# A change to a kernel

A Trainium2 kernel in Tile. Each change is traced through the code before it is run; then its result is given, and at the end why.

## The inputs

From the reference program:

~~~python
D_MODEL = 1024
BATCH = 1
SEQ = 256
DEPTH = 1
HEAD_DIM = 64
W_BR = D_MODEL // 2
N_BRANCH = 3
H_A = W_BR // HEAD_DIM
MOBA_BLOCK = 256
MOBA_TOPK = 3
MOBA_QCHUNK = 32
DIL_PAIRS = ((128, 1), (512, 4), (2048, 16))
N_DIL = len(DIL_PAIRS)
H_B = W_BR // HEAD_DIM
DIL_QCHUNK = 64
H_C = W_BR // HEAD_DIM
KV_C = 2
SWA_WINDOW = 128
N_BUCKETS = 32
REL_MAX_DIST = 2048
H_TOT = H_A + N_DIL * H_B + H_C
OFF_A = 0
OFF_B = H_A
OFF_C = H_A + N_DIL * H_B
EPS = 1e-6
NEG_INF = -1e30
SPLIT_SIZES = ([W_BR] * 4
               + [N_DIL * W_BR] * 3 + [W_BR]
               + [W_BR, KV_C * HEAD_DIM, KV_C * HEAD_DIM, W_BR]
               + [N_BRANCH * D_MODEL])
C_IN = int(sum(SPLIT_SIZES))
SPLIT_POINTS = [int(v) for v in np.cumsum(SPLIT_SIZES)[:-1]]
D_MIX = D_MODEL
ATTN_HEADS = (D_MIX // 2) // HEAD_DIM
ATTN_DIM = ATTN_HEADS * HEAD_DIM
CONV_DIM = D_MIX - ATTN_DIM
CONV_K = 3
IDX_HEADS = 8
IDX_DIM = 64
IDX_SCALE = (IDX_DIM ** -0.5) * (IDX_HEADS ** -0.5)
def setup_inputs(seed=0):
    out = dict(first_inputs(seed))
    for name, value in second_inputs(seed + 1).items():
        if name != "x":
            out[name + "_2"] = value
    return out
def setup_inputs(seed=0):
    import zlib
    import numpy as np
    out = dict(_drawn_inputs(seed))
    spreads = {}
    factors = {'ln_g': 3.984,
     'qk_g': 5.259,
     'sinks': 56.136,
     'norm1_g_2': 8.825,
     'q_norm_g_2': 64.0,
     'k_norm_g_2': 64.0,
     'kidx_norm_g_2': 48.888,
     'norm2_g_2': 8.0,
     'w_router_2': 3.931,
     'router_bias_2': 8.0,
     'w1_2': 3.971,
     'w3_2': 3.718,
     'w2_2': 3.7,
     'ws1_2': 3.541,
     'ws3_2': 3.36,
     'ws2_2': 3.353}
    for name, (base, spread) in spreads.items():
        noise = np.random.default_rng([zlib.crc32(name.encode()), seed]).standard_normal(out[name].shape)
        drawn = base * np.exp(spread * noise) if base else spread * noise
        out[name] = __import__('jax').numpy.asarray(drawn.astype(out[name].dtype))
    for name, factor in factors.items():
        out[name] = (out[name] * factor).astype(out[name].dtype)
    return out
~~~

## The kernel

This version passes the check below. Parts that the changes do not touch are left out, as marked.

~~~python
import math
from contextlib import ExitStack
import numpy as np
import concourse.bacc as bacc
import concourse.bass as bass
import concourse.tile as tile
from concourse import mybir
from concourse.bass_utils import run_bass_kernel_spmd
F32 = mybir.dt.float32
F32R = mybir.dt.float32r
I32 = mybir.dt.int32
AF = mybir.ActivationFunctionType
OP = mybir.AluOpType
AX = mybir.AxisListType
PSUM = bass.MemoryType.PSUM
DRAM = bass.MemoryType.DRAM
S = 256
D = 1024
KD = 8
NE = 64
BIG = 1e30
EPS = 1e-6
NREL = 384
QA, KA, VA, GA = 0, 512, 1024, 1536
QB, KB, VB, GB = 2048, 3584, 5120, 6656
QC, KC, VC, GC = 7168, 7680, 7808, 7936
GT = 8448
# ... lines 28 to 31 left out
    def add(name, c, idx):
        names.append((name, c))
        cols.append(idx[256 * c:256 * c + 256])
# ... lines 35 to 59 left out
ADA_EXTRA = (12, 24, 36)
POOL_PART, ROPE_CI, REL_CI, ADA_CI = 1024, 40, 2, 0
ATTN_SM, ATTN_PT, ATTN_STEP, ATTN_PV, ATTN_PACE, PTS_BUFS = 1, 2, 2, 1, (1, 1, 1), 3
STOP = False
RAW_BC, L2_KIWI, TM_K = 6, 0, (4, 6)
ADA_LAG, ADA_SKIP = 3, ()
# ... lines 66 to 102 left out
CM = {}
# ... lines 104 to 108 left out
CMW = _o
NSLOT = 2048
NB = 96
S2_BUFS = 28
SP_BUFS = 6
VEC = {}
# ... lines 115 to 120 left out
VECW = _o
def pk(w):
    n, c = w.shape
    return np.ascontiguousarray(w.reshape(n // 128, 128, c).transpose(1, 0, 2))
def cols(v):
    return v.reshape(-1, 128).T
# ... lines 127 to 144 left out
    def w13(w1, w3):
        e = w1.shape[0]
        z = np.concatenate([w1, w3], 2)
        return np.ascontiguousarray(z.reshape(e, KD, 128, 512).transpose(0, 2, 1, 3)).reshape(e, 128, -1)
    def w2p(w):
        e = w.shape[0]
        return np.ascontiguousarray(w.reshape(e, 2, 128, 1024).transpose(0, 2, 1, 3)).reshape(e, 128, -1)
# ... lines 152 to 174 left out
class Build:
    def __init__(self, tc, a, out, dbg=None):
        self.tc, self.nc, self.a, self.out, self.dbg = tc, tc.nc, a, out, dbg or {}
        self.flip = 0
        self.turn = {}
    def rot(self, pool, shape, dt, tag, bufs):
        i = self.turn.get(tag, 0)
        self.turn[tag] = (i + 1) % bufs
        return pool.tile(shape, dt, tag=f"{tag}_{i}", name=tag, bufs=1)
    def debug(self, name, t, at=None):
        if name in self.dbg:
            d = self.dbg[name] if at is None else self.dbg[name][:, at]
            self.nc.sync.dma_start(d, t)
    def copy(self, out, in_):
        self.flip ^= 1
        if self.flip:
            self.nc.scalar.activation(out, in_, AF.Copy)
        else:
            self.nc.vector.tensor_copy(out, in_)
    def behind(self, instructions):
        es = ExitStack()
        for i in instructions:
            es.enter_context(self.tc.issue_after(i))
        return es
    def fetch(self, src):
        n = src.shape[-1]
        raw = self.rot(self.wp, [128, 2048], F32, "raw", 3)[:, 0:n]
        self.last_load = self.nc.sync.dma_start(raw, src).ins
        return raw
# ... lines 204 to 217 left out
    def prime(self):
        a = self.a
        self.todo = ([a["w_in"][i] for i in range(len(L1_NAMES))] + [a["w_branch"][m] for m in range(8)]
                     + [a["w_out"][m] for m in range(4)] + [a["w_in2"][i] for i in range(len(L2_NAMES))]
                     + [a["w_out2"][m] for m in range(4)]
                     + [a["ws13"][:, 0:2048], a["ws13"][:, 2048:4096], a["ws2"]])
        self.hold = ()
        self.pool_part = POOL_PART
        self.ready = []
    def ahead(self):
        if self.todo:
            self.ready.append(self.split(self.fetch(self.todo.pop(0))))
    def weight(self):
        if len(self.ready) < 2:
            self.ahead()
        return self.ready.pop(0)
    def rsqrt(self, src, n, mul, dst, e=None):
        nc = self.nc
        e = e or nc.vector
        v = self.tiny.tile([128, 16], F32, tag="rv", name="rv")[:, 0:n]
        y = self.tiny.tile([128, 16], F32, tag="ry", name="ry")[:, 0:n]
        t = self.tiny.tile([128, 16], F32, tag="rt", name="rt")[:, 0:n]
# ... lines 240 to 254 left out
    def pst(self, shape, tag):
        t = self.rot(self.ps, [128, 512], F32, tag, 2)
        n = int(np.prod(shape[1:]))
        v = t[0:shape[0], 0:n]
        if len(shape) == 3:
            v = v.rearrange("p (a b) -> p a b", a=shape[1])
        return v
    def cm(self, n):
        lo, hi = CM[n]
        return self.cmat[:, lo:hi]
    def vec(self, n):
        lo, hi = VEC[n]
        return self.vecs[:, lo:hi]
    def small(self, shape, dt, tag, bufs=1):
        return self.mo.tile(shape, dt, tag=tag, name=tag, bufs=bufs)
    def s2(self, name, dt=F32, shape=(128, 2, S)):
        return self.s2p.tile(list(shape), dt, tag="s2", name=name)
    def wk(self, shape, tag, bufs, dt=F32):
        return self.rot(self.work, shape, dt, tag, bufs)
    def ss_add(self, ss, m):
        nc = self.nc
        sq = self.s2("sqx")
        nc.scalar.activation(sq, self.x[:, 2 * m:2 * m + 2, :], AF.Square)
        nc.vector.tensor_tensor(sq[:, 0, :], sq[:, 0, :], sq[:, 1, :], OP.add)
        for qt in range(2):
            nc.tensor.matmul(ss[:, qt, :], sq[:, 0, 128 * qt:128 * qt + 128], self.ones2, start=m == 0 and qt == 0,
                             stop=m == 3, skip_group_check=True)
    def ss_bc(self, ss):
        nc = self.nc
        r = self.tiny.tile([128, 4], F32, tag="rr", name="rr")
        self.rsqrt(ss.rearrange("p a b -> p (a b)"), 4, 1.0 / D, r)
        bc = self.pst([128, S], "O")
        for qt in range(2):
            nc.tensor.matmul(bc[:, 128 * qt:128 * qt + 128], r[:, 2 * qt:2 * qt + 1].to_broadcast([128, 128]),
                             self.vec("ident"))
        return r, bc
    def mm3(self, out, lh, ll, rh, rl, start, stop):
        nc = self.nc
        nc.tensor.matmul(out, lh, rh, start=start, stop=False)
        nc.tensor.matmul(out, lh, rl, start=False, stop=False)
        self.last_mm = nc.tensor.matmul(out, ll, rh, start=False, stop=stop).ins
    def proj_fm(self, wH, wL, xs, order=range(KD), slot=None, tag="mm"):
        ps = self.pst([128, 2, S], tag)
        for t in range(2):
            for n, k in enumerate(order):
                c = k * 256 + 128 * t
                xH, xL = xs(k)
                self.mm3(ps[:, t, :], wH[:, c:c + 128], wL[:, c:c + 128], xH, xL, n == 0, n == KD - 1)
            if slot:
                slot()
        return ps
    def proj_tm(self, wH, wL, xs, slot=None):
        ps = self.pst([128, 2, S], "mm")
        for t in range(2):
            for k in range(KD):
                c = k * 256
                xH, xL = xs(k)
                ts = slice(128 * t, 128 * t + 128)
                self.mm3(ps[:, t, :], xH[:, ts], xL[:, ts], wH[:, c:c + 256], wL[:, c:c + 256], k == 0, k == KD - 1)
            if slot:
                slot()
        return ps
    def proj_tm0(self, wH, wL, xs, slot):
        nc = self.nc
        ps = self.pst([128, 2, S], "mm")
        for part in range(2):
# ... lines 321 to 336 left out
    def head_norm(self, ps, nh, e=None):
        nc = self.nc
        sq = self.wk([128, 2 * S], "sq", 2)[:, 0:2 * nh * 64]
        nc.scalar.activation(sq.rearrange("p (t f) -> p t f", t=2), ps, AF.Square)
        ss = self.tiny.tile([128, 8], F32, tag="hss", name="hss")[:, 0:2 * nh]
        nc.vector.tensor_reduce(ss, sq.rearrange("p (h d) -> p h d", d=64), AX.X, OP.add)
        r = self.tiny.tile([128, 8], F32, tag="hr", name="hr")[:, 0:2 * nh]
        self.rsqrt(ss, 2 * nh, 1.0 / 64, r, e)
        return r
    def to_fm(self, src, nj):
        nc = self.nc
        tp = self.pst([128, nj, S], "T")
        for j in range(nj):
            for t in range(2):
                nc.tensor.transpose(tp[:, j, 128 * t:128 * t + 128], src[:, t, 128 * j:128 * j + 128],
                                    self.vec("ident"))
        return tp
    def attn_init(self):
        self.agenda = {}
        self.now = 0
        self.units = []
    def slot(self):
        for f in self.agenda.pop(self.now, []):
            f()
        if self.units:
            self.units.pop(0)()
        self.now += 1
    def drain(self):
        while self.units or self.agenda:
            self.slot()
    def later(self, d, f):
        self.agenda.setdefault(self.now + d, []).append(f)
    def attn(self, groups, load_tb, sinks, done, pace=1):
        nc = self.nc
        G = len(groups)
# ... lines 372 to 374 left out
        def qk(g):
            q, k, v = groups[g]
            if g == 0:
                for half in range(2):
                    st["m", half] = self.tiny.tile([128, 2, 4], F32, tag="am", name="am", bufs=4)
                    st["s", half] = self.tiny.tile([128, 2, 4], F32, tag="as", name="as", bufs=4)
                    st["t", half] = self.tiny.tile([128, 4], F32, tag="at", name="at", bufs=4)
# ... lines 382 to 427 left out
        def pt(g):
            for half in range(2):
                p = st["sp", half, g]
                t = self.pst([128, 384], "T")
                nc.tensor.transpose(t[:, 128:256], p[:, 0:128], self.vec("ident"))
                nc.tensor.transpose(t[:, 256:384], p[:, 128:256], self.vec("ident"))
                nc.tensor.transpose(t[:, 0:128], p[:, 256:384], self.vec("ident"))
                st["pt", half, g] = self.wk([128, 384], "pts", PTS_BUFS)
                self.copy(st["pt", half, g], t)
# ... lines 437 to 451 left out
    def run(self):
        tc, nc, a = self.tc, self.nc, self.a
        with ExitStack() as es:
            ent = es.enter_context
            self.const = ent(tc.tile_pool(name="const", bufs=1))
            self.tiny = ent(tc.tile_pool(name="tiny", bufs=3))
            self.mo = ent(tc.tile_pool(name="mo", bufs=1))
            self.wp = ent(tc.tile_pool(name="wp", bufs=3))
            self.ps = ent(tc.tile_pool(name="ps", bufs=2, space=PSUM))
            self.dram = ent(tc.tile_pool(name="dram", bufs=1, space=DRAM))
            self.vecs = self.const.tile([128, VECW], F32, tag="vecs", name="vecs")
            nc.sync.dma_start(self.vecs, a["vec"])
            self.prime()
            self.x = self.const.tile([128, KD, S], F32, tag="x", name="x")
# ... lines 466 to 471 left out
            self.cmat = self.const.tile([128, CMW], F32, tag="cmat", name="cmat")
            self.ones2 = self.const.tile([128, 2], F32, tag="ones2", name="ones2")
            nc.vector.memset(self.ones2, 1.0)
            self.hH = self.const.tile([128, KD, S], F32R, tag="hH", name="hH")
            self.hL = self.const.tile([128, KD, S], F32R, tag="hL", name="hL")
            self.ada = self.const.tile([128, 48], F32, tag="ada", name="ada")
            with ExitStack() as es1:
                ent1 = es1.enter_context
                self.work = ent1(tc.tile_pool(name="work", bufs=2))
                self.s2p = ent1(tc.tile_pool(name="s2p", bufs=S2_BUFS))
# ... lines 482 to 486 left out
            with tc.tile_pool(name="moe", bufs=1, reuse_waits="tile") as self.mp:
                self.moe()
    def xs(self, k):
        return self.hH[:, k, :], self.hL[:, k, :]
# ... lines 491 to 503 left out
        def fin():
            ps = self.pst([128, 2], "T")
            nc.tensor.matmul(ps, raw[:, 0, :], self.ones2)
            nc.vector.tensor_tensor(self.ada[:, m:m + 1], ps[:, 0:1], self.vec("b_ada")[:, m:m + 1], OP.add)
        self.later(ADA_LAG, fin)
    def layer1(self):
# ... lines 510 to 519 left out
        rext = self.dram.tile([40, NREL], F32, tag="rext", name="rext")
# ... lines 521 to 525 left out
        def raw_half(h):
            for k in range(4 * h, 4 * h + 4):
                g = self.vec("ln_g")[:, k:k + 1]
                H, L = xsH[k // 2][:, k % 2, :], xsL[k // 2][:, k % 2, :]
                nc.scalar.activation(H, x[:, k, :], AF.Copy, scale=g)
                nc.vector.scalar_tensor_tensor(L, x[:, k, :], g, H, OP.mult, OP.subtract)
            p = slice(1024 * h, 1024 * h + 1024)
            nc.scalar.activation(hi[:, p], self.raw0[:, p], AF.Copy)
            nc.vector.tensor_tensor(lo[:, p], self.raw0[:, p], hi[:, p], OP.subtract)
        def proj_raw(ps, h, wH, wL):
            for part in range(2):
                for k in range(4 * h, 4 * h + 4):
                    w = slice(256 * k, 256 * k + 256)
                    H, L = xsH[k // 2][:, k % 2, :], xsL[k // 2][:, k % 2, :]
# ... lines 540 to 581 left out
        th = self.small([128, 8], F32, "silt")
# ... lines 583 to 589 left out
        def tb_load(row, step):
            t = self.wk([128, 2, 256], "tb", 3)
            r0 = rext[row:row + 1, :]
            nc.gpsimd.dma_start(t, bass.AP(r0.tensor, r0.offset, [[1, 128], [step * NREL, 2], [1, 256]]))
            return lambda half, qt: t[:, half, 0:256] if qt == 0 else t[:, half, 128:256]
        T = {}
        br = {}
        GI = {"qa": 0, "ka": 1, "qb": 2, "kb": 3, "qc": 4}
        def qk_chunk(name, c, ps, r1=None):
# ... lines 599 to 609 left out
            def fin():
                tp = self.to_fm(qn, 2)
                gi = GI[name[:2]]
                if isq:
                    nc.scalar.activation(dst.rearrange("p j (t f) -> p (j t) f", t=2),
                                         tp.rearrange("p j (t f) -> p (j t) f", t=2)[:, :, ::-1], AF.Copy,
                                         scale=gq[:, gi:gi + 1])
                else:
                    nc.scalar.activation(dst, tp, AF.Copy, scale=self.vec("qkg")[:, gi:gi + 1])
# ... lines 619 to 628 left out
            def fin():
                tp = self.to_fm(qn, 1)
                nc.scalar.activation(kv[:, 0:1, :], tp, AF.Copy, scale=self.vec("qkg")[:, 5:6])
# ... lines 632 to 659 left out
            def f(o):
                name, c = ("ga", "gb", "gc")[i], j // 2
                if (i, c) not in br:
                    br[i, c] = (self.s2("bH", F32R), self.s2("bL", F32R))
                bH, bL = br[i, c]
                t = self.wk([128, S], "hn", 4)
                nc.vector.tensor_tensor(t.rearrange("p (q f) -> p q f", q=2),
                                        o.rearrange("p (q f) -> p q f", q=2)[:, :, ::-1],
                                        T[name, c][:, j % 2, :].rearrange("p (q f) -> p q f", q=2), OP.mult)
                nc.scalar.activation(bH[:, j % 2, :], t, AF.Copy)
                nc.vector.tensor_tensor(bL[:, j % 2, :], t, bH[:, j % 2, :], OP.subtract)
# ... lines 671 to 762 left out
        cs = self.small([128, 2, 2, 8], F32, "rp_cs")
# ... lines 764 to 801 left out
    def rope_apply(self, qn, name, nh):
        nc = self.nc
        C, Sn = (z.unsqueeze(2).to_broadcast([128, 2, nh, 16]) for z in self.rope[name])
        sw = self.tiny.tile([128, 2, 4, 16], F32, tag="rsw", name="rsw", bufs=1)[:, :, 0:nh, :]
        for half in range(2):
            o = slice(8 * half, 8 * half + 8)
            w = slice(8 - 8 * half, 16 - 8 * half)
            nc.vector.tensor_tensor(sw[:, :, :, o], qn[:, :, :, w], Sn[:, :, :, o], OP.mult)
        q16 = qn[:, :, :, 0:16]
        nc.vector.tensor_tensor(q16, q16, C, OP.mult)
        nc.vector.tensor_tensor(q16, q16, sw, OP.add)
    def raw_start(self, g, ada0):
        nc = self.nc
        st = self.raw = {"ada0": ada0}
        sc = st["sc"] = self.tiny.tile([128, 8], F32, tag="nsc", name="nsc")
        nc.vector.scalar_tensor_tensor(sc, self.ada[:, ada0 + 8:ada0 + 16], 1.0, g, OP.add, OP.mult)
        b = self.ada[:, ada0:ada0 + 8]
        b2 = st["b2"] = self.tiny.tile([128, 8, 2], F32R, tag="nb2", name="nb2", bufs=1)
        nc.vector.tensor_copy(b2[:, :, 0], b)
        nc.vector.tensor_tensor(b2[:, :, 1], b, b2[:, :, 0], OP.subtract)
        st["H"], st["L"] = [], []
    def raw_split(self, m):
# ... lines 824 to 827 left out
        H = st["H"][m]
# ... lines 829 to 835 left out
    def raw_mm(self, ps, k, wH, wL):
        nc, st = self.nc, self.raw
        H, L = st["H"][k // 2][:, k % 2, :], st["L"][k // 4][:, k % 4, :]
        nc.tensor.matmul(ps, wH, H, start=k == 0, stop=False)
        nc.tensor.matmul(ps, wL, H, start=False, stop=False)
        nc.tensor.matmul(ps[:, 0:S], wH, L, start=False, stop=k == KD - 1)
    def raw_end(self, ps, dst, tag):
        nc, st = self.nc, self.raw
        b = self.tiny.tile([128, 1], F32, tag="rb" + tag, name="rb", bufs=1)
        nc.vector.tensor_reduce(b, ps[:, S:S + 2], AX.X, OP.add)
        nc.vector.tensor_tensor(dst, ps[:, 0:S], st["bc"], OP.mult)
        return b
# ... lines 848 to 866 left out
    def layer2(self):
        tc, nc, a = self.tc, self.nc, self.a
        x = self.x
        T = {}
# ... lines 871 to 909 left out
            def fin_ki():
                tp = self.to_fm(kn.rearrange("p t u d -> p t (u d)"), 1)
                nc.scalar.activation(ki, tp[:, 0, :], AF.Copy, scale=self.rgain["kin"])
            self.later(1, fin_ki)
        mix = {}
        def mixed(k, src):
            c = k // 2
            if c not in mix:
                mix[c] = (self.s2("mH", F32R), self.s2("mL", F32R))
            H, L = mix[c][0][:, k % 2, :], mix[c][1][:, k % 2, :]
            nc.scalar.activation(H, src, AF.Copy)
            nc.vector.tensor_tensor(L, src, H, OP.subtract)
# ... lines 922 to 959 left out
                def fin():
                    nc.scalar.activation(dst, self.to_fm(qn, 2), AF.Copy, scale=gain)
# ... lines 962 to 987 left out
        def select(n):
            if n == 0:
                nc.vector.tensor_tensor(score, score, self.cm("causal"), OP.subtract)
                self.debug("score", score)
            m8 = self.tiny.tile([128, 8], F32, tag="m8", name="m8")
            for r in range(4):
                lo, hi = ((0, 256), (256, 384))[n // 2]
                nc.vector.max(m8, score[:, lo:hi])
                nc.vector.match_replace(score[:, lo:hi], m8, score[:, lo:hi], -3.0e38)
            if n == 3:
                nc.vector.tensor_scalar(mask, score, -2.0e38, BIG, OP.is_gt, OP.mult)
                nc.vector.tensor_tensor(mask, mask, self.cm("causal"), OP.max)
        def heads(j):
            c, jj = j // 2, j % 2
            vs = lambda half: slice(128 * jj + 64 * half, 128 * jj + 64 * half + 64)
            mtb = lambda half, qt: mask[:, 0:256] if qt == 0 else mask[:, 256:384]
            self.attn([(T["q", c][:, jj, :], T["k", c][:, jj, :], lambda half, t: T["v", c][:, t, vs(half)])],
                      lambda g: mtb, (None, None), lambda o: mixed(4 + j, o))
# ... lines 1006 to 1061 left out
        def token_major(qt):
            if qt == 0:
                self.tmH = self.rot(self.wp, [128, 2048], F32R, "wh", 3).rearrange("p (t d) -> p t d", t=2)
                self.tmL = self.rot(self.wp, [128, 2048], F32R, "wl", 3).rearrange("p (t d) -> p t d", t=2)
            for kk in range(2):
                tp = self.pst([128, 512], "T")
                for k in range(4):
                    nc.tensor.transpose(tp[:, 128 * k:128 * k + 128],
                                        xf[2 * kk + k // 2][:, k % 2, 128 * qt:128 * qt + 128], self.vec("ident"))
                hs = slice(512 * kk, 512 * kk + 512)
                rq = r[:, 2 * qt:2 * qt + 1]
                nc.scalar.activation(self.tmH[:, qt, hs], tp, AF.Copy, scale=rq)
                nc.vector.scalar_tensor_tensor(self.tmL[:, qt, hs], tp, rq, self.tmH[:, qt, hs], OP.mult, OP.subtract)
        ab = self.shared_a({TM_K[qt]: lambda qt=qt: token_major(qt) for qt in range(2)})
        for g in range(2):
            u = self.s2("sha")
# ... lines 1078 to 1080 left out
    def router(self, ps, lrow, r):
        nc, a = self.nc, self.a
        rt = [self.s2("r"), self.s2("r"), self.s2("r", shape=(128, 512))]
        free = [r[:, t, s:s + 128].rearrange("p (a b) -> p a b", a=2) for r in rt[:2] for t in range(2) for s in (0, 128)]
        w = lambda n: free.pop()
        lg, sa, sb, sel, G = w("r_lg"), w("r_sa"), w("r_sb"), w("r_sel"), w("r_G")
        for qt in range(2):
# ... lines 1088 to 1096 left out
        nc.vector.tensor_tensor(sa, sa, sb, OP.add)
        rb = self.vec("rb").unsqueeze(1).to_broadcast([128, 2, NE])
        nc.vector.tensor_tensor(sb, sa, rb, OP.add)
        m8 = self.tiny.tile([128, 2, 8], F32, tag="rm8", name="rm8")
# ... lines 1101 to 1110 left out
        nc.vector.tensor_copy(cnt, cps[:, 0:2])
        rk = self.pst([128, 2, NE], "O")
        nc.tensor.matmul(rk[:, 0, :], lt, sel[:, 0, :])
        nc.tensor.matmul(rk[:, 1, :], self.ones2[:, 0:1].to_broadcast([128, 128]), sel[:, 0, :], start=True, stop=False)
        nc.tensor.matmul(rk[:, 1, :], lt, sel[:, 1, :], start=False, stop=True)
        rs = w("r_rs")
        nc.vector.scalar_tensor_tensor(rs, rk, 1.0, sel, OP.add, OP.mult)
        sb_ps = self.pst([128, NE], "O")
        nc.tensor.matmul(sb_ps, cnt[:, 0:1].to_broadcast([64, 128]), lt[0:64, 0:64])
        sg = w("r_sg")
# ... lines 1121 to 1125 left out
        self.sgT = self.small([64, S], F32R, "sgT")
        nc.scalar.activation(self.sgT, gps, AF.Copy)
        nb = self.small([64, 4], F32, "nb")
        nc.vector.tensor_scalar(nb[:, 0:1], cnt[:, 0:1], 0.5, None, OP.is_gt)
# ... lines 1130 to 1139 left out
        self.slots()
        self.places = [self.place(0)]
        io = self.cm("iota")[0:64, 0:NB]
        e1, e2 = rt[2][0:64, 0:NB], rt[2][0:64, 128:128 + NB]
        nc.vector.tensor_scalar(e1, io, st[:, 0:1], nb[:, 0:1], OP.is_equal, OP.mult)
        nc.vector.tensor_scalar(e2, io, st[:, 3:4], nb[:, 1:2], OP.is_equal, OP.mult)
        p2 = self.small([64, 4], F32, "p2")
        nc.vector.tensor_copy(p2[:, 0:1], self.cm("pcol")[0:64, :])
        nc.vector.tensor_copy(p2[:, 2:3], st[:, 1:2])
        nc.vector.tensor_scalar(p2[:, 3:4], st[:, 1:2], 128.0, None, OP.add)
        lps = self.pst([1, 2, NB], "O")
        nc.tensor.matmul(lps[:, 0, :], p2[:, 0:1], e1, start=True, stop=False)
        nc.tensor.matmul(lps[:, 0, :], p2[:, 0:1], e2, start=False, stop=True)
        nc.tensor.matmul(lps[:, 1, :], p2[:, 2:3], e1, start=True, stop=False)
        nc.tensor.matmul(lps[:, 1, :], p2[:, 3:4], e2, start=False, stop=True)
        self.elist = self.small([1, 2, NB], I32, "elist")
        nc.vector.tensor_copy(self.elist, lps)
        nps = self.pst([1, 2], "O")
        nc.tensor.matmul(nps, nb[:, 2:3], self.ones2[0:64, :])
# ... lines 1159 to 1161 left out
        den = self.tiny.tile([128, 2], F32, tag="rden", name="rden")
# ... lines 1163 to 1166 left out
        self.debug("G", G.rearrange("p a b -> p (a b)"))
        self.mtH = self.small([128, 2, NE + 2], F32R, "mtH")
        self.mtL = self.small([128, 2, NE + 2], F32R, "mtL")
        nc.vector.tensor_copy(self.mtH[:, :, 0:NE], G)
        nc.vector.tensor_tensor(self.mtL[:, :, 0:NE], G, self.mtH[:, :, 0:NE], OP.subtract)
        for qt in range(2):
            nc.vector.tensor_scalar(self.mtH[:, qt, NE:NE + 2], self.cm("pcol").to_broadcast([128, 2]), 128.0 * qt,
                                    None, OP.add)
            nc.vector.tensor_scalar(self.mtL[:, qt, NE:NE + 2], self.cm("pcol").to_broadcast([128, 2]), 0.0,
                                    None, OP.mult)
        self.EB = self.small([66, NB, 2], F32, "EB")
        nc.gpsimd.memset(self.EB[64:66], 0.0)
        nc.gpsimd.memset(self.EB[64:65, :, 1:2], 1.0)
        nc.gpsimd.memset(self.EB[0:64, :, 1:2], 0.0)
        nc.vector.tensor_tensor(self.EB[0:64, :, 0], e1, e2, OP.add)
    def slots(self):
        h = [t[:, 2 * i:2 * i + 2, :].rearrange("p a b -> p (a b)") for t in (self.hH, self.hL) for i in range(4)]
        self.E, self.yH, self.yL = h[0:2], h[2:4], h[4:6]
        self.one = h[6:8]
    def place(self, c):
        nc, st, iota = self.nc, self.st, self.cm("iota")
        se = self.small([64, 2], F32, f"se{c}")
        nc.vector.tensor_scalar(se, st[:, 1:3], -512.0 * c, None, OP.add)
        one, E = self.one[c % 2][0:64], self.E[c % 2][0:66]
        nc.vector.tensor_scalar(one, iota[0:64], se[:, 0:1], None, OP.is_ge)
        nc.vector.scalar_tensor_tensor(E[0:64], iota[0:64], se[:, 1:2], one, OP.is_lt, OP.mult)
        nc.vector.tensor_scalar(E[64:66], iota[64:66], -1.0, None, OP.is_ge)
        P = (self.yH, self.yL)[c % 2]
        for t in range(2):
            R = self.pst([128, 512], "O")
            nc.tensor.matmul(R, self.sgT[:, 128 * t:128 * t + 128], E[0:64])
            self.last_place = nc.vector.scalar_tensor_tensor(P[t], R, -512.0 * c, iota, OP.add, OP.is_equal).ins
        return E, P
    def shared_a(self, between):
        w = [self.weight(), self.weight()]
        ab = [[self.pst([128, S + 2], tag) for t in range(2)] for tag in ("mm", "S")]
        for k in range(KD):
            if k in between:
# ... lines 1205 to 1210 left out
        if KD in between:
            between[KD]()
        return ab
    def shared_b(self, ab):
        nc = self.nc
        hH, hL = self.s2("shH", F32R), self.s2("shL", F32R)
        for t in range(2):
            (ua, b0), (ub, b1) = ab[0][t], ab[1][t]
            th = self.wk([128, S], "hn", 4)
            nc.scalar.activation(ua, ua, AF.Identity, bias=b0)
            nc.scalar.activation(th, ua, AF.Tanh, scale=0.5)
            nc.vector.scalar_tensor_tensor(th, th, 1.0, ua, OP.add, OP.mult)
            nc.vector.scalar_tensor_tensor(th, ub, b1, th, OP.add, OP.mult)
            nc.scalar.activation(hH[:, t, :], th, AF.Copy, scale=0.5)
            nc.vector.scalar_tensor_tensor(hL[:, t, :], th, 0.5, hH[:, t, :], OP.mult, OP.subtract)
        wH, wL = self.weight()
        for m in range(4):
            ps = self.pst([128, 2, S], ("mm", "S")[m % 2])
            for t in range(2):
                d = 2 * m + t
# ... lines 1231 to 1233 left out
            for t in range(2):
                d = 2 * m + t
                nc.vector.scalar_tensor_tensor(self.x[:, d, :], ps[:, t, :], self.ada[:, 40 + d:41 + d],
                                               self.x[:, d, :], OP.mult, OP.add)
    def moe(self):
# ... lines 1239 to 1241 left out
        def tile(shape, dt, tag, bufs=1):
            return mp.tile(shape, dt, tag=tag, name=tag, bufs=bufs)
        XT = tile([128, KD, NSLOT + 128], F32, "XT")
        ME = tile([66, NSLOT + 128], F32, "ME")
        nc.gpsimd.memset(XT[:, :, NSLOT:], 0.0)
        nc.gpsimd.memset(ME[:, NSLOT:], 0.0)
        rawt = lambda: self.rot(self.wp, [128, 2048], F32, "raw", 3)
        wht = lambda: self.rot(self.wp, [128, 2048], F32R, "wh", 3)
        wlt = lambda: self.rot(self.wp, [128, 2048], F32R, "wl", 3)
        rw = [rawt(), rawt()]
        rv = rawt()
        rw2 = [rv[:, 0:1024], rv[:, 1024:2048]]
        def load_w(h, e, p):
            c = 2048 * h + 1024 * p
            nc.sync.dma_start(rw[h][:, 1024 * p:1024 * p + 1024],
                              a["w13"][bass.ds(e, 1), :, c:c + 1024].rearrange("a p n -> p (a n)"))
        def load_v(f, e):
            nc.sync.dma_start(rw2[f], a["w2"][bass.ds(e, 1), :, 1024 * f:1024 * f + 1024]
                              .rearrange("a p n -> p (a n)"))
        e0 = nc.sync.value_load(self.elist[0:1, 0, 0:1], min_val=0, max_val=NE - 1)
        for h in range(2):
            for p in range(2):
                load_w(h, e0, p)
        dst_tags = ("S", "S", "T", "T")
        p_ins = []
        for c in range(4):
            cs = slice(512 * c, 512 * c + 512)
            E, P = self.places[c]
            if c < 3:
                self.places.append(self.place(c + 1))
            if c == 0:
                p_ins.append(self.last_place)
            for k in range(KD + 1):
                dst = self.pst([128, 512], dst_tags[k % 4])
                for t in range(2):
                    if k < KD:
                        lH, lL = self.tmH[:, t, 128 * k:128 * k + 128], self.tmL[:, t, 128 * k:128 * k + 128]
                        o = dst
                    else:
                        lH, lL, o = self.mtH[:, t, :], self.mtL[:, t, :], dst[0:66]
                    nc.tensor.matmul(o, lH, P[t], start=t == 0, stop=False)
                    nc.tensor.matmul(o, lL, P[t], start=False, stop=t == 1)
                if k == KD:
                    nc.vector.tensor_tensor(ME[:, cs], dst[0:66], E, OP.mult)
                elif k % 2:
                    nc.vector.tensor_scalar(XT[:, k, cs], dst, self.ada[:, 24 + k:25 + k], None, OP.add)
                else:
                    nc.scalar.activation(XT[:, k, cs], dst, AF.Identity, bias=self.ada[:, 24 + k:25 + k])
        WH, WL = [wht(), wht()], [wlt(), wlt()]
        VH_, VL_ = (z.rearrange("p t d -> p (t d)") for z in (self.tmH, self.tmL))
        VH = [VH_[:, 1024 * f:1024 * f + 1024] for f in range(2)]
        VL = [VL_[:, 1024 * f:1024 * f + 1024] for f in range(2)]
        xH = [tile([128, 4, 128], F32R, f"xH{h}") for h in range(2)]
        xL = [tile([128, 4, 128], F32R, f"xL{h}") for h in range(2)]
        tH = tile([128, 2, 128], F32R, "tH")
        tL = tile([128, 2, 128], F32R, "tL")
        Q = tile([128, S], F32R, "Q")
        th = tile([128, S], F32, "th")
        ht = tile([128, S], F32, "ht")
        meta = tile([128, 2], F32, "meta")
        mslice = tile([66, 128], F32, "mslice")
        acc2 = [self.pst([128, 512], t) for t in ("S", "S", "T", "T")]
        acc = [acc2[d // 2][:, S * (d % 2):S * (d % 2) + S] for d in range(KD)]
        pa = self.pst([128, 512], "mm")
        py = [self.pst([128, 512], "mm"), self.pst([128, 512], "O")]
        pm = self.pst([128, 512], "O")
        half = lambda p: slice(1024 * p, 1024 * p + 1024)
        def split_wh(h, p):
            nc.scalar.activation(WH[h][:, half(p)], rw[h][:, half(p)], AF.Copy)
        def split_wl(h, p):
            nc.vector.tensor_tensor(WL[h][:, half(p)], rw[h][:, half(p)], WH[h][:, half(p)], OP.subtract)
        def split_vh(f):
            nc.scalar.activation(VH[f], rw2[f], AF.Copy)
        def split_vl(f):
            nc.gpsimd.tensor_tensor(VL[f], rw2[f], VH[f], OP.subtract)
        def xsrc(h, s):
            return XT[:, 4 * h:4 * h + 4, bass.ds(s, 128)]
        def split_xh(h, s):
            nc.vector.tensor_scalar(xH[h], xsrc(h, s), 1.0, None, OP.mult)
        def split_xl(h, s):
            nc.vector.tensor_tensor(xL[h], xsrc(h, s), xH[h], OP.subtract)
        def stage_a(h, part):
            for k in range(4):
                ws = slice(512 * k, 512 * k + 512)
                if part == 0:
                    nc.tensor.matmul(pa, xH[h][:, k, :], WH[h][:, ws], start=h == 0 and k == 0, stop=False)
                    nc.tensor.matmul(pa, xL[h][:, k, :], WH[h][:, ws], start=False, stop=False)
                else:
                    nc.tensor.matmul(pa, xH[h][:, k, :], WL[h][:, ws], start=False, stop=h == 1 and k == 3)
        def tanh():
            nc.scalar.activation(th, pa[:, 0:256], AF.Tanh, scale=0.5)
        def hidden1():
            nc.vector.scalar_tensor_tensor(th, th, 1.0, pa[:, 0:256], OP.add, OP.mult)
        def hidden2():
            nc.vector.scalar_tensor_tensor(ht, th, meta[:, 0:1], pa[:, 256:512], OP.mult, OP.mult)
        tsrc = py[1][:, 0:256].rearrange("p (a b) -> p a b", a=2)
        def stage_t():
            for f in range(2):
                nc.tensor.transpose(py[1][:, 128 * f:128 * f + 128], ht[:, 128 * f:128 * f + 128], self.vec("ident"))
        def split_th():
            nc.scalar.activation(tH, tsrc, AF.Copy)
        def split_tl():
            nc.vector.tensor_tensor(tL, tsrc, tH, OP.subtract)
        def stage_b(h):
            hs = slice(512 * h, 512 * h + 512)
            for f in range(2):
                nc.tensor.matmul(py[h], tH[:, f, :], VH[f][:, hs], start=f == 0, stop=False)
                nc.tensor.matmul(py[h], tL[:, f, :], VH[f][:, hs], start=False, stop=False)
            for f in range(2):
                nc.tensor.matmul(py[h], tH[:, f, :], VL[f][:, hs], start=False, stop=f == 1)
        def split_yh(h):
            nc.scalar.activation(yH[h], py[h], AF.Copy)
        def split_yl(h):
            nc.vector.tensor_tensor(yL[h], py[h], yH[h], OP.subtract)
        def stage_c(h):
            for d in range(4 * h, 4 * h + 4):
                ds = slice(128 * (d % 4), 128 * (d % 4) + 128)
                nc.tensor.matmul(acc[d], yH[h][:, ds], Q, start=False, stop=False, skip_group_check=True)
                nc.tensor.matmul(acc[d], yL[h][:, ds], Q, start=False, stop=True, skip_group_check=True)
        def meta_slice(s):
            nc.vector.tensor_scalar(mslice, ME[:, bass.ds(s, 128)], 1.0, None, OP.mult)
        def meta_mm(b):
            nc.tensor.matmul(pm[:, 0:2], mslice, self.EB[:, bass.ds(b, 1), :].rearrange("p a b -> p (a b)"))
        def meta_copy():
            nc.vector.tensor_copy(meta, pm[:, 0:2])
        def make_q():
            nc.vector.tensor_scalar(Q, iota[:, 0:S], meta[:, 1:2], None, OP.is_equal)
        yH, yL, zr = self.yH, self.yL, self.one[0]
        nc.vector.tensor_scalar(zr, iota, 0.0, None, OP.mult)
        for d2 in range(4):
            nc.tensor.matmul(acc2[d2], zr[:, 0:128], zr, start=True, stop=False, skip_group_check=True)
        nc.vector.memset(ht, 0.0)
        with self.behind(p_ins):
            for p in range(2):
                split_wh(0, p)
                split_wl(0, p)
        for h in range(2):
            split_xh(h, 0)
            split_xl(h, 0)
        meta_slice(0)
        meta_mm(0)
        nc.vector.memset(meta, 0.0)
        e1 = nc.sync.value_load(self.elist[0:1, 0, 1:2], min_val=0, max_val=NE - 1)
        for p in range(2):
            load_w(0, e1, p)
            split_wh(1, p)
        n = nc.values_load(self.ecnt[0:1, 0:1], min_val=0, max_val=NB - 2)
        with tc.For_i(0, n, 1, iteration_sync="reg_based") as iv:
            with tc.manual_schedule():
                e0, e1, e2 = (nc.sync.value_load(self.elist[0:1, 0, bass.ds(iv + i, 1)], min_val=0, max_val=NE - 1)
                              for i in range(3))
                load_v(0, e0)
                make_q()
                stage_t()
                stage_a(0, 0)
                split_th()
                split_wl(1, 0)
                stage_a(0, 1)
                split_tl()
                stage_b(0)
                stage_b(1)
                split_wl(1, 1)
                s1 = nc.vector.value_load(self.elist[0:1, 1, bass.ds(iv + 1, 1)], min_val=0, max_val=NSLOT)
                meta_copy()
                split_xh(0, s1)
                stage_a(1, 0)
                split_wh(0, 1)
                split_wh(0, 0)
                split_yh(0)
                split_wl(0, 1)
                meta_slice(s1)
                split_yl(0)
                split_vh(0)
                load_v(1, e0)
                stage_a(1, 1)
                stage_c(0)
                split_vl(0)
                split_xl(0, s1)
                load_w(1, e1, 0)
                split_yh(1)
                meta_mm(iv + 1)
                split_wl(0, 0)
                split_vh(1)
                split_vl(1)
                tanh()
                split_yl(1)
                split_xh(1, s1)
                load_w(1, e1, 1)
                split_wh(1, 0)
                hidden1()
                split_wh(1, 1)
                load_w(0, e2, 1)
                hidden2()
                load_w(0, e2, 0)
                split_xl(1, s1)
                stage_c(1)
        make_q()
# ... lines 1439 to 1446 left out
        for p in range(KD // 2):
            for d in (2 * p, 2 * p + 1):
                xd, gate = self.x[:, d, :], self.ada[:, 40 + d:41 + d]
                if d not in (1, 3, 5):
                    nc.vector.scalar_tensor_tensor(xd, acc[d], gate, xd, OP.mult, OP.add)
                else:
                    o = tile([128, S], F32, "o", 2)
                    nc.scalar.activation(o, acc[d], AF.Copy, scale=gate)
                    nc.gpsimd.tensor_tensor(xd, o, xd, OP.add)
            nc.sync.dma_start(self.out[:, 2 * S * p:2 * S * p + 2 * S],
                              self.x[:, 2 * p:2 * p + 2, :].rearrange("p a b -> p (a b)"))
def build(nc, packed, dbg_shapes=None):
    aps = {k: nc.dram_tensor(k, v.shape, mybir.dt.from_np(v.dtype), kind="ExternalInput").ap()
           for k, v in packed.items()}
    out = nc.dram_tensor("out", (128, KD * S), F32, kind="ExternalOutput").ap()
    dbg = {k: nc.dram_tensor("dbg_" + k, s, F32, kind="ExternalOutput").ap() for k, s in (dbg_shapes or {}).items()}
    with tile.TileContext(nc) as tc:
        Build(tc, aps, out, dbg).run()
def kernel(**inputs):
    packed = pack_inputs(inputs)
    nc = bacc.Bacc("TRN2", target_bir_lowering=False, num_devices=1)
    build(nc, packed)
    r = run_bass_kernel_spmd(nc, [packed], core_ids=[0])
    o = np.asarray(r.results[0]["out"]).reshape(128, KD, S).transpose(2, 1, 0).reshape(1, S, D)
    return np.ascontiguousarray(o)
~~~

## The check

Each version is built for the chip and then run in the instruction-level simulator with its race detector on. The run must end, and the outputs must be finite and agree with the reference within bounds. A version can fail by a data race, a semaphore race, a deadlock, NaN or inf, wrong values, a read of memory that it has not written, or a refusal by the build. The simulator fills memory that was never written with NaN and refuses most reads of bytes that still belong to an earlier tile. Tile gives a tile its slot at its first write; tiles of one tag take their slots in the order in which the code first writes them, while other ready work may be reordered; a deadlock over slots is found when the kernel is built. The race detector takes semaphore waits and drains, with what follows from them, as order. Queue order serves between TensorE's matmuls and transposes, except in the row-tile case below; on another engine it does not order a compute instruction's write after an earlier compute instruction's read, whatever the distance. It also counts as data races, when nothing orders them, two engines on one PSUM bank and 32-partition quadrant, reads included; two matmuls from different row tiles of one tiling mode into one bank and quadrant; and two Pool instructions in which different Q7 cores both read or both write the same 16 partitions, the cores being counted from each operand's start partition. A wait on an engine's compute instruction covers its earlier compute instructions. Most reads of SBUF or PSUM bytes last written under another tensor's name are refused, padding included.

## Change 1, to the kernel above

~~~diff
--- before.py
+++ after.py
@@ -1262,35 +1262,9 @@
         for h in range(2):
             for p in range(2):
                 load_w(h, e0, p)
-        dst_tags = ("S", "S", "T", "T")
-        p_ins = []
-        for c in range(4):
-            cs = slice(512 * c, 512 * c + 512)
-            E, P = self.places[c]
-            if c < 3:
-                self.places.append(self.place(c + 1))
-            if c == 0:
-                p_ins.append(self.last_place)
-            for k in range(KD + 1):
-                dst = self.pst([128, 512], dst_tags[k % 4])
-                for t in range(2):
-                    if k < KD:
-                        lH, lL = self.tmH[:, t, 128 * k:128 * k + 128], self.tmL[:, t, 128 * k:128 * k + 128]
-                        o = dst
-                    else:
-                        lH, lL, o = self.mtH[:, t, :], self.mtL[:, t, :], dst[0:66]
-                    nc.tensor.matmul(o, lH, P[t], start=t == 0, stop=False)
-                    nc.tensor.matmul(o, lL, P[t], start=False, stop=t == 1)
-                if k == KD:
-                    nc.vector.tensor_tensor(ME[:, cs], dst[0:66], E, OP.mult)
-                elif k % 2:
-                    nc.vector.tensor_scalar(XT[:, k, cs], dst, self.ada[:, 24 + k:25 + k], None, OP.add)
-                else:
-                    nc.scalar.activation(XT[:, k, cs], dst, AF.Identity, bias=self.ada[:, 24 + k:25 + k])
         WH, WL = [wht(), wht()], [wlt(), wlt()]
-        VH_, VL_ = (z.rearrange("p t d -> p (t d)") for z in (self.tmH, self.tmL))
-        VH = [VH_[:, 1024 * f:1024 * f + 1024] for f in range(2)]
-        VL = [VL_[:, 1024 * f:1024 * f + 1024] for f in range(2)]
+        VH = [tile([128, 1024], F32R, "VH0"), self.tmH[:, 0, :]]
+        VL = [tile([128, 1024], F32R, "VL0"), self.tmL[:, 0, :]]
         xH = [tile([128, 4, 128], F32R, f"xH{h}") for h in range(2)]
         xL = [tile([128, 4, 128], F32R, f"xL{h}") for h in range(2)]
         tH = tile([128, 2, 128], F32R, "tH")
@@ -1300,11 +1274,10 @@
         ht = tile([128, S], F32, "ht")
         meta = tile([128, 2], F32, "meta")
         mslice = tile([66, 128], F32, "mslice")
-        acc2 = [self.pst([128, 512], t) for t in ("S", "S", "T", "T")]
-        acc = [acc2[d // 2][:, S * (d % 2):S * (d % 2) + S] for d in range(KD)]
         pa = self.pst([128, 512], "mm")
-        py = [self.pst([128, 512], "mm"), self.pst([128, 512], "O")]
-        pm = self.pst([128, 512], "O")
+        py = [self.pst([128, 512], "mm")]
+        pm = []
+        yH, yL = self.yH, self.yL
         half = lambda p: slice(1024 * p, 1024 * p + 1024)
         def split_wh(h, p):
             nc.scalar.activation(WH[h][:, half(p)], rw[h][:, half(p)], AF.Copy)
@@ -1334,14 +1307,14 @@
             nc.vector.scalar_tensor_tensor(th, th, 1.0, pa[:, 0:256], OP.add, OP.mult)
         def hidden2():
             nc.vector.scalar_tensor_tensor(ht, th, meta[:, 0:1], pa[:, 256:512], OP.mult, OP.mult)
-        tsrc = py[1][:, 0:256].rearrange("p (a b) -> p a b", a=2)
+        tsrc = lambda: py[1][:, 0:256].rearrange("p (a b) -> p a b", a=2)
         def stage_t():
             for f in range(2):
                 nc.tensor.transpose(py[1][:, 128 * f:128 * f + 128], ht[:, 128 * f:128 * f + 128], self.vec("ident"))
         def split_th():
-            nc.scalar.activation(tH, tsrc, AF.Copy)
+            nc.scalar.activation(tH, tsrc(), AF.Copy)
         def split_tl():
-            nc.vector.tensor_tensor(tL, tsrc, tH, OP.subtract)
+            nc.vector.tensor_tensor(tL, tsrc(), tH, OP.subtract)
         def stage_b(h):
             hs = slice(512 * h, 512 * h + 512)
             for f in range(2):
@@ -1361,32 +1334,91 @@
         def meta_slice(s):
             nc.vector.tensor_scalar(mslice, ME[:, bass.ds(s, 128)], 1.0, None, OP.mult)
         def meta_mm(b):
-            nc.tensor.matmul(pm[:, 0:2], mslice, self.EB[:, bass.ds(b, 1), :].rearrange("p a b -> p (a b)"))
+            nc.tensor.matmul(pm[-1][:, 0:2], mslice, self.EB[:, bass.ds(b, 1), :].rearrange("p a b -> p (a b)"))
         def meta_copy():
-            nc.vector.tensor_copy(meta, pm[:, 0:2])
+            nc.vector.tensor_copy(meta, pm[-1][:, 0:2])
         def make_q():
             nc.vector.tensor_scalar(Q, iota[:, 0:S], meta[:, 1:2], None, OP.is_equal)
-        yH, yL, zr = self.yH, self.yL, self.one[0]
+        def first_block():
+            with self.behind(p_ins):
+                for h in range(2):
+                    for p in range(2):
+                        split_wh(h, p)
+                        split_wl(h, p)
+                for h in range(2):
+                    split_xh(h, 0)
+                    split_xl(h, 0)
+            load_v(0, e0)
+            load_v(1, e0)
+            for h in range(2):
+                for p in range(2):
+                    load_w(h, e1, p)
+            meta_slice(0)
+            pm.append(self.pst([128, 512], "O"))
+            meta_mm(0)
+            meta_copy()
+        def first_hidden():
+            for h in range(2):
+                for part in range(2):
+                    stage_a(h, part)
+            tanh()
+            hidden1()
+            hidden2()
+            split_vh(0)
+            split_vl(0)
+        def second_block():
+            for p in range(2):
+                split_wh(0, p)
+                split_wl(0, p)
+            for p in range(2):
+                split_wh(1, p)
+                load_w(0, e2, p)
+            for h in range(2):
+                split_xh(h, s1)
+                split_xl(h, s1)
+            meta_slice(s1)
+            py.append(self.pst([128, 512], "O"))
+            pm.append(self.pst([128, 512], "O"))
+            meta_mm(1)
+        e1, e2 = (nc.sync.value_load(self.elist[0:1, 0, i:i + 1], min_val=0, max_val=NE - 1) for i in (1, 2))
+        s1 = nc.vector.value_load(self.elist[0:1, 1, 1:2], min_val=0, max_val=384)
+        dst_tags = ("S", "S", "T", "T")
+        p_ins = []
+        for c in range(4):
+            cs = slice(512 * c, 512 * c + 512)
+            E, P = self.places[c]
+            if c < 3:
+                self.places.append(self.place(c + 1))
+            if c == 0:
+                p_ins.append(self.last_place)
+            for k in range(KD + 1):
+                dst = self.pst([128, 512], dst_tags[k % 4])
+                for t in range(2):
+                    if k < KD:
+                        lH, lL = self.tmH[:, t, 128 * k:128 * k + 128], self.tmL[:, t, 128 * k:128 * k + 128]
+                        o = dst
+                    else:
+                        lH, lL, o = self.mtH[:, t, :], self.mtL[:, t, :], dst[0:66]
+                    nc.tensor.matmul(o, lH, P[t], start=t == 0, stop=False)
+                    nc.tensor.matmul(o, lL, P[t], start=False, stop=t == 1)
+                if k == KD:
+                    nc.vector.tensor_tensor(ME[:, cs], dst[0:66], E, OP.mult)
+                elif k % 2:
+                    nc.vector.tensor_scalar(XT[:, k, cs], dst, self.ada[:, 24 + k:25 + k], None, OP.add)
+                else:
+                    nc.scalar.activation(XT[:, k, cs], dst, AF.Identity, bias=self.ada[:, 24 + k:25 + k])
+            if c < 3:
+                (first_block, first_hidden, second_block)[c]()
+        acc2 = [self.pst([128, 512], t) for t in ("S", "S", "T", "T")]
+        acc = [acc2[d // 2][:, S * (d % 2):S * (d % 2) + S] for d in range(KD)]
+        split_vh(1)
+        nc.vector.tensor_tensor(VL[1], rw2[1], VH[1], OP.subtract)
+        zr = self.one[0]
         nc.vector.tensor_scalar(zr, iota, 0.0, None, OP.mult)
         for d2 in range(4):
             nc.tensor.matmul(acc2[d2], zr[:, 0:128], zr, start=True, stop=False, skip_group_check=True)
-        nc.vector.memset(ht, 0.0)
-        with self.behind(p_ins):
-            for p in range(2):
-                split_wh(0, p)
-                split_wl(0, p)
-        for h in range(2):
-            split_xh(h, 0)
-            split_xl(h, 0)
-        meta_slice(0)
-        meta_mm(0)
-        nc.vector.memset(meta, 0.0)
-        e1 = nc.sync.value_load(self.elist[0:1, 0, 1:2], min_val=0, max_val=NE - 1)
-        for p in range(2):
-            load_w(0, e1, p)
-            split_wh(1, p)
         n = nc.values_load(self.ecnt[0:1, 0:1], min_val=0, max_val=NB - 2)
-        with tc.For_i(0, n, 1, iteration_sync="reg_based") as iv:
+        with tc.For_i(1, n, 1, iteration_sync="reg_based") as iv:
             with tc.manual_schedule():
                 e0, e1, e2 = (nc.sync.value_load(self.elist[0:1, 0, bass.ds(iv + i, 1)], min_val=0, max_val=NE - 1)
                               for i in range(3))
@@ -1450,7 +1482,7 @@
                 if d not in (1, 3, 5):
                     nc.vector.scalar_tensor_tensor(xd, acc[d], gate, xd, OP.mult, OP.add)
                 else:
-                    o = tile([128, S], F32, "o", 2)
+                    o = (th, ht)[p % 2]
                     nc.scalar.activation(o, acc[d], AF.Copy, scale=gate)
                     nc.gpsimd.tensor_tensor(xd, o, xd, OP.add)
             nc.sync.dma_start(self.out[:, 2 * S * p:2 * S * p + 2 * S],
~~~

### Trace

1. The hunks in diff order.
- The four-chunk placement loop moves down, past the helper definitions.
- `VH[0]`/`VL[0]` become new moe tiles `VH0`/`VL0`. `VH[1]`/`VL[1]` become `self.tmH[:, 0, :]` and `self.tmL[:, 0, :]`.
- `acc2` moves after the placement loop. `py` starts with one "mm" tile, `pm` starts empty, and `yH, yL` are bound earlier.
- `tsrc` becomes a lambda. `meta_mm` and `meta_copy` use `pm[-1]`.
- `first_block`, `first_hidden` and `second_block` are new and run after chunks 0, 1 and 2. `e1`, `e2` and `s1` are loaded before them.
- `split_vh(1)` and a VectorE subtraction into `VL[1]` are added after the chunks. The memsets of `ht` and `meta` go.
- `For_i(0, n)` becomes `For_i(1, n)`.
- The final `o` reuses `th` or `ht`.

2. Space. `VH0` and `VL0` add 4096 bytes each and the two `o` tiles give back 2048, a growth of 6144 per partition. Printed large tiles after the change: x, hH and hL 24576; raw, wh and wl 9 × 8192 = 73728; XT 8 × 2176 × 4 = 69632; ME 8704; VH0/VL0 8192; xH/xL 8192; tH/tL 2048; Q/th/ht 3072; mslice 512. That is 198656, plus a small `meta`. The Trainium skill's SBUF page gives about 208 KiB usable, 212992 bytes, leaving about 14 KB for vecs, cmat, mo and tiny. Their widths (`VECW`, `CMW`) are partly left out, so the total cannot be formed. This stays a residual risk.

3. Does the state at iv = 1 match what the loop expects? An iteration finishes block iv−1 (`make_q`, `stage_t`, `stage_b`, `stage_c`) and computes the hidden values of block iv. On entry at 1 it needs:
- `ht`, `VH`, `VL` and `meta` of block 0;
- `pm` with block 1's meta;
- `xH`/`xL`, `WH[0]`, `WL[0]`, `WH[1]` of block 1;
- `rw[1]` of block 1 and `rw[0]` of block 2.

4. Weights against that list. `first_block` splits both halves of `rw[0]` and `rw[1]` holding e0, then loads e1 into both. `second_block` splits `rw[0]` into `WH[0]` and `WL[0]`, splits `rw[1]` into `WH[1]`, and loads e2 into `rw[0]`. `rw[1]` keeps block 1, which `split_wl(1, 0)` and `split_wl(1, 1)` read in the loop. Every item matches. In a middle trip, iv = 5, `load_w(1, e1, ·)` fetches block 6 and `load_w(0, e2, ·)` block 7, the same shape. In the last trip iv = n−1, at most 93, so the index iv+2 reaches 95 < NB = 96.

5. Meta. `meta_mm(0)` writes pm[0] and `meta_copy` fills all of `meta` (mslice is [66,128], so 128 output rows). `hidden2` uses column 0; at iv = 1 `make_q` uses column 1 of block 0. Then `meta_copy` takes pm[-1], by then the second tile, written by `meta_mm(1)`. Closed; the removed memset is not needed.

6. Hidden of block 0. `first_hidden` runs `stage_a` as (0,0), (0,1), (1,0), (1,1): start falls on the first matmul and stop on the last. `pa` is one "mm" bank with no other group, so the `has_written` clearing in the Trainium skill's PSUM page harms nothing. `hidden2` writes all [128,256] of `ht` before the transposes in the loop, so the removed memset of `ht` leaves nothing unwritten.

7. Could the early reads of XT or ME meet unwritten columns? Block 0 reads columns 0..127 after chunk 0 has written 0..511. `s1` has bound 384, so the window ends by 512, inside chunk 0. Is the bound true? `place` gives each expert the slots from st[:,1] up to st[:,2], and 2048 slots for 256 tokens suggests packed ranges. The second list entry would then start after the first expert, at most 256, or at 128 as its second block. The lines forming `st` are left out; the printed ones put the start within 384. `s1` is loaded on VectorE and used only in VectorE reads.

8. `VH[1]` overlays tmH row 0, which placement matmuls still read for t = 0. Is it written too early? `split_vh(1)` and the `VL[1]` subtraction stand after the c = 3 loop, so Tile orders them after those reads. `first_hidden` writes only `VH[0]`/`VL[0]`, the new tiles. `rw2[1]` holds e0 from `first_block`, and the loop's `load_v(1, e0)` for block 1 follows in the code. Operands are SBUF with partition start 0; VectorE and GpSimd are both allowed them.

9. "O" slots. The sequence is place(1) two, pm[0] one, place(2) two, place(3) two, py[1], pm[1]. Does place(2) wait on pm[0] in a cycle? pm[0] needs mslice, which needs ME chunk 0, which needs place(0) only; its reader `meta_copy` needs no later place. place(2) is used by chunk 2. No cycle. py[1] and pm[1] alternate in the rotation, so they get different banks, and no later place asks for O. py[1] is first written by `stage_t`, before any read of it.

10. The other banks. Each chunk takes five S and four T tiles. `acc2` asks for two S and two T after chunk 3, so each waits for that chunk's evacuation. "mm" is held by `pa` and py[0] and used by no placement matmul. Eight banks in all.

11. Aliases of hH and hL. Even chunks' P is yH and odd chunks' P is yL. The new functions touch neither, because `stage_c` and `split_yh` first run in the loop. `zr = self.one[0]` was last written in place(2), and its write follows place(3), which uses one[1]. Closed by the order in the code.

12. Closures and ordering edges. `e0`, `e1`, `e2`, `s1` and `p_ins` are bound before the first call and rebound only in the loop, after the last call. `p_ins` holds place(1)'s last VectorE instruction, which does not depend on `first_block`, so the edge makes no cycle.

13. The tail. d = 1 uses `th`, d = 3 `ht`, d = 5 `th` again. The ScalarE write for d = 5 follows GpSimd's read for d = 1 on the same tile, which Tile tracks. Both are F32 [128,256]. The left-out tail at 1439 to 1446 is not guessed at; the helpers keep their names and arguments.

14. Weighing. No race, slot cycle, unwritten read or wrong block index appears. The riskiest new access is the XT window at `s1` while later chunks are still being written; `max_val=384` and chunk 0's 512 columns close it. What remains is the space total and the unseen `st` lines. The forecast is a pass.

Verdict before the run: it passes the check (chance of passing: 84 in 100).

### Result

The version passed the check.

## Why change 1 passed

A near version deadlocked:

~~~text
DeadlockException: Deadlock detected!
Tile O_7723 (needed by I-7724, InstMatmult from kernel.py::1197) is waiting for a slot of tag 'O_1' of pool 'ps' (bufs=1); all of that tag's slots are held by O_7601.
Tile S_7844 (needed by I-7845, InstMatmult from kernel.py::1399) is waiting for a slot of tag 'S_0' of pool 'ps' (bufs=1); all of that tag's slots are held by S_7820.
Tile S_7850 (needed by I-7851, InstMatmult from kernel.py::1399) is waiting for a slot of tag 'S_1' of pool 'ps' (bufs=1); all of that tag's slots are held by S_7826.
[cut]
~~~

From that version to this one:

~~~diff
--- before.py
+++ after.py
@@ -1276,6 +1276,6 @@
         mslice = tile([66, 128], F32, "mslice")
         pa = self.pst([128, 512], "mm")
-        py = [self.pst([128, 512], "mm"), self.pst([128, 512], "O")]
-        pm = self.pst([128, 512], "O")
+        py = [self.pst([128, 512], "mm")]
+        pm = []
         yH, yL = self.yH, self.yL
         half = lambda p: slice(1024 * p, 1024 * p + 1024)
@@ -1308,12 +1308,12 @@
         def hidden2():
             nc.vector.scalar_tensor_tensor(ht, th, meta[:, 0:1], pa[:, 256:512], OP.mult, OP.mult)
-        tsrc = py[1][:, 0:256].rearrange("p (a b) -> p a b", a=2)
+        tsrc = lambda: py[1][:, 0:256].rearrange("p (a b) -> p a b", a=2)
         def stage_t():
             for f in range(2):
                 nc.tensor.transpose(py[1][:, 128 * f:128 * f + 128], ht[:, 128 * f:128 * f + 128], self.vec("ident"))
         def split_th():
-            nc.scalar.activation(tH, tsrc, AF.Copy)
+            nc.scalar.activation(tH, tsrc(), AF.Copy)
         def split_tl():
-            nc.vector.tensor_tensor(tL, tsrc, tH, OP.subtract)
+            nc.vector.tensor_tensor(tL, tsrc(), tH, OP.subtract)
         def stage_b(h):
             hs = slice(512 * h, 512 * h + 512)
@@ -1335,7 +1335,7 @@
             nc.vector.tensor_scalar(mslice, ME[:, bass.ds(s, 128)], 1.0, None, OP.mult)
         def meta_mm(b):
-            nc.tensor.matmul(pm[:, 0:2], mslice, self.EB[:, bass.ds(b, 1), :].rearrange("p a b -> p (a b)"))
+            nc.tensor.matmul(pm[-1][:, 0:2], mslice, self.EB[:, bass.ds(b, 1), :].rearrange("p a b -> p (a b)"))
         def meta_copy():
-            nc.vector.tensor_copy(meta, pm[:, 0:2])
+            nc.vector.tensor_copy(meta, pm[-1][:, 0:2])
         def make_q():
             nc.vector.tensor_scalar(Q, iota[:, 0:S], meta[:, 1:2], None, OP.is_equal)
@@ -1355,4 +1355,5 @@
                     load_w(h, e1, p)
             meta_slice(0)
+            pm.append(self.pst([128, 512], "O"))
             meta_mm(0)
             meta_copy()
@@ -1377,4 +1378,6 @@
                 split_xl(h, s1)
             meta_slice(s1)
+            py.append(self.pst([128, 512], "O"))
+            pm.append(self.pst([128, 512], "O"))
             meta_mm(1)
         e1, e2 = (nc.sync.value_load(self.elist[0:1, 0, i:i + 1], min_val=0, max_val=NE - 1) for i in (1, 2))
~~~

The easiest place to break was the two-slot "O" rotation, which placement shares with the metadata. `pm.append(self.pst([128, 512], "O"))` in `first_block` gives block 0 its own tile, whose last reader is the `meta_copy()` right after `meta_mm(0)`. That chain needs only chunk 0, hence `place(0)`. The lasting `py[1]` and second `pm` tiles are requested in `second_block`, after `place(3)`, so no later placement waits for them.

In the near version, one `pm` was requested before the chunk loop and written after chunk 0. The loop still uses it, so its slot stays held. The request order is `py[1]`, `pm`, two for `place(1)`, two for `place(2)`, so the t = 1 tile of `place(2)` takes `pm`'s tag. The message fits: O_7723 needs O_1, held by O_7601, likely `pm`. Counting ids on to S_7820 as the k = 0 tile of chunk 2 makes O_7723 that t = 1 tile.

Chunk 2 needs `place(2)`, and the loop's use of `pm` comes after it. The S waits follow, likely chunk 2's k = 4 and 5 behind k = 0 and 1. The deciding rule, slots held to the last use and taken in code order, comes from the check's text and this message. The early `py[1]` is first written in the loop, so it likely held nothing. This was a build deadlock; no program reached a chip.

The trace in hindsight. The forecast was right. Step 9 decided it: it lists the O requests, finds that pm[0] "needs ME chunk 0, which needs place(0) only", and places py[1] and pm[1] after `place(3)`. That is the near version's fault, closed by the right lines. Recounted: the byte sum 198656, the growth 6144, five S and four T per chunk, and the last index 95 all hold. Step 2 could not form the space total and step 7 guessed at the left-out `st` lines behind the bound 384; the pass settles both, the bound only for this run and these inputs in the simulator. The tail between the loop and the output was left out too.

To carry over. When a tile from a rotating tag is used both in a prologue and in a later loop, list that tag's requests in code order and check that no tile needed before the loop rotates onto a slot held until the loop. Request the lasting tiles after the last temporary user, and give the prologue a short-lived tile of its own.
